# A change to a kernel

A Trainium2 kernel in Tile. Each change is traced through the code before it is run; then its result is given, and at the end why.

## The inputs

From the reference program:

~~~python
D_MODEL = 2048
BATCH = 1
SEQ = 256
DEPTH = 1
DEC_BATCH = 8
DEC_SEQ = 1
PAST_LEN = 2048
PAGE_SIZE = 128
D_MIX = 2 * D_MODEL
D_CONV_GRP = D_MIX // 4
D_SSM = D_MIX - D_CONV_GRP
HEAD_DIM = 64
N_SSM_HEADS = D_SSM // HEAD_DIM
N_SSM_GROUPS = 8
HEADS_PER_GROUP = N_SSM_HEADS // N_SSM_GROUPS
D_STATE = 128
SSM_CONV_W = 4
CONV_MOD_W = 31
CHUNK = 128
D_XBC = D_SSM + 2 * N_SSM_GROUPS * D_STATE
D_IN_PROJ = 2 * D_CONV_GRP + D_SSM + D_XBC + N_SSM_HEADS
D_FF = 5632
PLE_DIM = 256
EPS = 1e-6
kernel_name = "hymba_conformer_ssd_macaron_step"
~~~

The reference program's inputs, by name, type and shape:

~~~text
x_prompt: float32 [1, 256, 2048]
x_sample: float32 [8, 1, 2048]
state_conv_mod: float32 [1, 8, 30, 1024]
state_ssm_conv: float32 [1, 8, 3, 5120]
state_ssm: float32 [1, 8, 48, 64, 128]
p_prompt: float32 [1, 1, 256, 256]
p_sample: float32 [1, 8, 1, 256]
norm_ffn1_pre: float32 [1, 2048]
w_ffn1_gate: float32 [1, 2048, 5632]
w_ffn1_up: float32 [1, 2048, 5632]
w_ffn1_down: float32 [1, 5632, 2048]
norm_ffn1_post: float32 [1, 2048]
norm_mix_pre: float32 [1, 2048]
w_in: float32 [1, 2048, 10288]
conv_mod_w: float32 [1, 31, 1024]
conv_mod_b: float32 [1, 1024]
conv_mod_ln_g: float32 [1, 1024]
conv_mod_ln_b: float32 [1, 1024]
ssm_conv_w: float32 [1, 4, 5120]
ssm_conv_b: float32 [1, 5120]
dt_bias: float32 [1, 48]
a_log: float32 [1, 48]
d_skip: float32 [1, 48]
ssm_norm_g: float32 [1, 3072]
w_out: float32 [1, 4096, 2048]
norm_mix_post: float32 [1, 2048]
norm_ffn2_pre: float32 [1, 2048]
w_ffn2_gate: float32 [1, 2048, 5632]
w_ffn2_up: float32 [1, 2048, 5632]
w_ffn2_down: float32 [1, 5632, 2048]
norm_ffn2_post: float32 [1, 2048]
norm_ple_pre: float32 [1, 2048]
w_ple_gate: float32 [1, 2048, 2048]
w_ple_proj: float32 [1, 256, 2048]
norm_ple_post: float32 [1, 2048]
~~~

## The kernel

This version passes the check below. Parts that the changes do not touch are left out, as marked.

~~~python
from collections import deque
from contextlib import ExitStack, nullcontext
import concourse.bass as bass
import concourse.tile as tile
from concourse import mybir
from concourse._compat import with_exitstack
from concourse.masks import make_identity
F32 = mybir.dt.float32
F32R = mybir.dt.float32r
AF = mybir.ActivationFunctionType
ALU = mybir.AluOpType
AX = mybir.AxisListType
LN_EXP = "natural_log_exp_and_others"
TABLES = {
    AF.Silu: "silu_and_others", AF.Sigmoid: "sigmoid_and_others", AF.Exp: LN_EXP, AF.Ln: LN_EXP,
}
P = 128
NP_ = 256
NS = 8
T = NP_ + NS
XSTRIDE = 576
DM = 2048
KD = DM // P
FF = 5632
KF = FF // P
CM = 8
GRP = 8
HPG = 6
GAINS = (("mix_post", "ffn2_pre"), ("ffn2_post", "ple_pre"))
NH = 48
KW = 31
EPS = 1e-6
MT_A, MT_B, MT_Z, MT_X, MT_BM, MT_CM, MT_DT = 0, 8, 16, 40, 64, 72, 80
FF_CHUNKS = [(0, 16), (16, 32), (32, 44)]
FIRST_FF, FIRST_IN, FIRST_PG = 7, 8, 7
PP = (8, 12)
GLU_IN = (0, 2, 4, 6)
def _in_order():
    out = [("dt", MT_DT)]
    glu = 0
    def pair():
        nonlocal glu
        out.append(("gb", MT_B + glu))
        out.append(("ga", MT_A + glu))
        glu += 1
    for g in range(GRP):
        z = [("z", MT_Z + 3 * g + j) for j in range(3)]
        if g == 0:
            out.extend(z)
            out.append(("C", MT_CM))
        out.append(("B", MT_BM + g))
        out.append(("x", MT_X + 3 * g))
        if g and g in GLU_IN:
            pair()
        out.append(("x", MT_X + 3 * g + 1))
        if not g:
            pair()
        out.append(("x", MT_X + 3 * g + 2))
        if g + 1 < GRP:
            out.append(("C", MT_CM + g + 1))
        if g:
            out.extend(z)
    while glu < CM:
        pair()
    return out
IN_ORDER = _in_order()
def _plan():
    plan = []
    k16 = list(range(KD))
    def embed(lo, hi):
        plan.append(("pp", [0, 1], list(range(lo, hi))))
    def ffn(i):
        gu = f"gu{i}"
        for q in range(8):
            plan.append((gu, k16[2 * q : 2 * q + 2], list(range(FIRST_FF))))
        for lo, hi in FF_CHUNKS:
            for m in range(max(2 * lo, FIRST_FF), 2 * hi):
                plan.append((gu, k16, [m]))
            for m in range(KD):
                plan.append((f"dn{i}", list(range(lo, hi)), [m]))
    ffn(1)
    embed(0, PP[0])
    first = [m for _, m in IN_ORDER[:FIRST_IN]]
    for q in range(8):
        plan.append(("in", k16[2 * q : 2 * q + 2], first))
    for _, m in IN_ORDER[FIRST_IN:]:
        plan.append(("in", k16, [m]))
    for q in range(6):
        plan.append(("out", list(range(CM + 4 * q, CM + 4 * q + 4)), [0, 1, 2, 3]))
    for m in range(4, KD, 2):
        for q in range(3):
            plan.append(("out", list(range(CM + 8 * q, CM + 8 * q + 8)), [m, m + 1]))
    for m in range(0, KD, 2):
        plan.append(("out", list(range(CM)), [m, m + 1]))
    embed(PP[0], PP[1])
    ffn(2)
    embed(PP[1], KD)
    for q in range(8):
        plan.append(("pg", k16[2 * q : 2 * q + 2], list(range(FIRST_PG))))
    for m in range(FIRST_PG, KD):
        plan.append(("pg", k16, [m]))
    return plan
PLAN = _plan()
_COLS = {}
_off = 0
for _n, _w in (
    ("ffn1_pre", KD), ("ffn1_post", KD), ("mix_pre", KD), ("mix_post", KD),
    ("ffn2_pre", KD), ("ffn2_post", KD), ("ple_pre", KD), ("ple_post", KD),
    ("cmw", CM * KW), ("cmb", CM), ("lng", CM), ("lnb", CM),
    ("scw", 160), ("scb", 40), ("dsk", 24), ("sng", 24), ("dtb", 1), ("alog", 1),
):
    _COLS[_n] = (_off, _w)
    _off += _w
NV = _off
class Weights:
    AHEAD = 2
    def __init__(self, tc, pool, w):
        self.tc, self.pool, self.w = tc, pool, w
        self.at = 0
        self.done = []
        self.hold = None
        self.later = deque()
        self.own = None
    def load(self, between=(), then=(), keep=lambda ins: ins, defer=None):
        tc, nc, i = self.tc, self.tc.nc, len(self.done)
        n = len(PLAN[i][1]) * len(PLAN[i][2])
        src = self.w[i, :, : n * P].rearrange("p (n c) -> p n c", n=n)
        step = 8 if i else 4
        tiles = []
        with nullcontext() if between else tc.high_priority(offset=1000):
            for a in range(0, n, 8):
                behind = between[a // 8]() if a // 8 < len(between) else None
                m = min(8, n - a)
                own = PLAN[i][0] == "pp" and self.own
                raw, hi, lo = (
                    (own or self.pool).tile(
                        [P, 8, P], t, tag=tag, bufs=1 if own else 4, name=f"{tag}{i}_{a}"
                    )[:, :m, :]
                    for t, tag in ((F32, "wraw"), (F32R, "whi"), (F32R, "wlo"))
                )
                for c in range(0, m, step):
                    d = min(m, c + step)
                    self.dma = nc.sync.dma_start(raw[:, c:d], src[:, a + c : a + d, :])
                    def high(hi=hi[:, c:d], raw=raw[:, c:d]):
                        self.hi = nc.scalar.copy(hi, raw).ins
                    if a and defer == "second":
                        self.later.append(high)
                    else:
                        with nullcontext() if behind is None else tc.issue_after(behind):
                            high()
                    def low(lo=lo[:, c:d], raw=raw[:, c:d], hi=hi[:, c:d]):
                        self.lo = keep(
                            nc.vector.tensor_tensor(out=lo, in0=raw, in1=hi.bitcast(F32), op=ALU.subtract)
                        ).ins
                    if defer:
                        self.later.append(low)
                        continue
                    with nullcontext() if self.hold is None else tc.issue_after(self.hold):
                        low()
                if a // 8 < len(then):
                    then[a // 8]()
                tiles += [(hi[:, k, :], lo[:, k, :]) for k in range(m)]
        self.done.append(tiles)
    def flush(self, behind=None):
        with self.tc.issue_after(behind) if behind else nullcontext(), self.tc.high_priority(offset=1000):
            self.later.popleft()()
    def next(self, fill=True, defer=None, more=False):
        want = min(self.at + 1 + self.AHEAD, len(PLAN))
        while fill and len(self.done) < want:
            self.load(defer=defer)
        if more:
            self.load(defer="second")
        tiles, self.done[self.at] = self.done[self.at], None
        self.at += 1
        return tiles
@with_exitstack
def kernel_body(ctx: ExitStack, tc: tile.TileContext, a: dict):
    nc = tc.nc
    PS = bass.MemoryType.PSUM
    cpool = ctx.enter_context(tc.tile_pool(name="cpool", bufs=1))
    xpool = ctx.enter_context(tc.tile_pool(name="xpool", bufs=32))
    wpool = ctx.enter_context(tc.tile_pool(name="wpool", bufs=4))
    apool = ctx.enter_context(tc.tile_pool(name="apool", bufs=1))
    actx = ctx.enter_context(ExitStack())
    ps = ctx.enter_context(tc.tile_pool(name="ps", bufs=3, space=PS))
    acc_ps = actx.enter_context(tc.tile_pool(name="acc_ps", bufs=5, space=PS))
    dram = ctx.enter_context(tc.tile_pool(name="dram", bufs=1, space=bass.MemoryType.DRAM))
    uid = [0]
    def nm(s):
        uid[0] += 1
        return f"{s}_{uid[0]}"
    def acc_tile():
        return acc_ps.tile([P, T], F32, tag="acc", bufs=5, name=nm("acc"))
    def ps_tile(shape):
        return ps.tile(shape, F32, tag="ps", bufs=3, name=nm("ps"))
    def tmp():
        return apool.tile([P, T], F32, tag="tmp", bufs=6, name=nm("tmp"))
    def act_tile():
        t = xpool.tile([P, XSTRIDE], F32R, tag="act", bufs=32, name=nm("act"))
        return t[:, : 2 * T].rearrange("p (i t) -> p i t", i=2)
    def ytile():
        return apool.tile([P, T], F32, tag="y", bufs=16, name=nm("y"))
    def h_tile():
        return apool.tile([P, 4, T], F32, tag="h", bufs=4, name=nm("h"))
    def rtile():
        return apool.tile([P, T], F32, tag="rr", bufs=3, name=nm("rr"))
    def V(name, i=0):
        o = _COLS[name][0] + i
        return vec[:, o : o + 1]
    def tt(out, in0, in1, op, eng=None):
        return (eng or nc.vector).tensor_tensor(out=out, in0=in0, in1=in1, op=op)
    def stt(out, in0, scalar, in1, op0, op1):
        return nc.vector.scalar_tensor_tensor(
            out=out, in0=in0, scalar=scalar, in1=in1, op0=op0, op1=op1
        )
    order = {"last": None, "set": None}
    def after(ins):
        if order["last"] is not None:
            tc.add_manual_dep(
                ins, order["last"].name,
                mybir.DependencyInfo(mybir.DependencyClass.NoSync, mybir.DependencyReason.DATA),
                reason="table order",
            )
        order["last"] = ins
    def table(name):
        if order["set"] != name:
            order["set"] = name
            after(nc.scalar.preload_act_table_set(name).ins)
    def act(out, in_, func, bias=0.0, scale=1.0):
        if func in TABLES:
            table(TABLES[func])
        i = nc.scalar.activation(out=out, in_=in_, func=func, bias=bias, scale=scale)
        if func in TABLES:
            after(i.ins)
        return i
    traced = [None]
    def mm3(acc, wt, x, first, last, keep=lambda ins: ins):
        hi, lo = wt
        keep(nc.tensor.matmul(acc, hi, x[:, 0, :], start=first, stop=False))
        keep(nc.tensor.matmul(acc, hi, x[:, 1, :], start=False, stop=False))
        traced[0] = keep(nc.tensor.matmul(acc, lo, x[:, 0, :], start=False, stop=last)).ins
        return traced[0]
    def split(x, gain=None, keep=lambda ins: ins):
        t = act_tile()
        if gain is None:
            nc.scalar.copy(t[:, 0, :], x)
            tt(t[:, 1, :], x, t[:, 0, :].bitcast(F32), ALU.subtract)
        else:
            act(t[:, 0, :], x, AF.Identity, scale=gain)
            keep(stt(t[:, 1, :], x, gain, t[:, 0, :].bitcast(F32), ALU.mult, ALU.subtract))
        return t
    class SumSq:
        def __init__(self, n, tag="run", pool=None, direct=1, fast=False, eng=None, urgent=False):
            self.n, self.i, self.tag, self.pool = n, 0, tag, pool or apool
            self.eng, self.urgent = eng or nc.gpsimd, urgent
            self.direct, self.fast, self.parts = direct, fast, []
        def add(self, x, gain=1.0):
            if self.i == 0:
                self.run = self.pool.tile([P, T], F32, tag=self.tag, bufs=1, name=nm("run"))
                act(self.run, x, AF.Square, scale=gain)
                self.parts.append(self.run)
                self.i = 1
            else:
                s = tmp()
                if self.i == self.n - 1 and self.fast:
                    tt(s, x, x, ALU.mult)
                else:
                    with tc.high_priority() if self.urgent and self.i == self.n - 1 else nullcontext():
                        self.squared = act(s, x, AF.Square, scale=gain).ins
                self.add_plain(s)
        def add_plain(self, s):
            if self.i == 0:
                self.run = self.pool.tile([P, T], F32, tag=self.tag, bufs=1, name=nm("run"))
                nc.scalar.copy(self.run, s)
                self.parts.append(self.run)
            elif self.i < self.n - self.direct:
                tt(self.run, self.run, s, ALU.add, self.eng)
            else:
                self.parts.append(s)
            self.i += 1
        def total(self, behind=None, keep=lambda ins: ins, between=None):
            p = ps_tile([P, T])
            with tc.issue_after(behind) if behind is not None else nullcontext():
                for i, s in enumerate(self.parts):
                    last = i == len(self.parts) - 1
                    if last and between:
                        between()
                    keep(nc.tensor.matmul(p, ones, s, start=i == 0, stop=last))
            return p
    def rsqrt(out, x, bias=0.0, scale=1.0):
        act(out, x, AF.Ln, bias=bias, scale=scale)
        act(out, out, AF.Exp, scale=-0.5)
    def rms_scale(p, n):
        r = rtile()
        rsqrt(r, p, eps1, 1.0 / n)
        return r
    vec = cpool.tile([P, NV], F32, name="vec")
    ident = cpool.tile([P, P], F32, name="ident")
    make_identity(nc, ident)
    ones = cpool.tile([P, P], F32, name="ones")
    nc.gpsimd.memset(ones, 1.0)
    eps1 = cpool.tile([P, 1], F32, name="eps1")
    nc.gpsimd.memset(eps1, EPS)
    ws = Weights(tc, wpool, a["w"])
    h4 = [h_tile() for _ in range(4)]
    def H(k):
        return h4[k // 4][:, k % 4, :]
    bg = deque()
    def warm(n, p=None):
        p = ps_tile([P, P]) if p is None else p
        for _ in range(n):
            tc.keep_in_program_order(nc.tensor.matmul(p, ones, ident, start=True, stop=True))
        return p
    def gemm_first(xs, kts, nunits, nm=4, late=None, aside=(5, 6)):
        accs = [ps_tile([P, T]) if m in aside else acc_tile() for m in range(nm)]
        n = 0
        per = len(kts) // nunits
        for _ in range(nunits):
            w = ws.next()
            for kk in range(per):
                end = late and n == len(kts) - 1
                for m in range(nm):
                    if end and m == 3:
                        late()
                    keep = tc.keep_in_program_order if end and m else lambda ins: ins
                    mm3(accs[m], w[nm * kk + m], xs[kts[n]], n == 0, n == len(kts) - 1, keep)
                n += 1
        return accs
    def gemm_one(xs, kts, acc=None, **how):
        acc = acc_tile() if acc is None else acc
        for n, wt in enumerate(ws.next(**how)):
            mm3(acc, wt, xs[kts[n]], n == 0, n == len(kts) - 1)
        assert n == len(kts) - 1
        return acc
    def ffn(xs, sq, done, ysq, how):
        r, eq = rtile(), rtile()
        spare = []
        def scale():
            p = sq.total(keep=tc.keep_in_program_order)
            spare.append(p)
            rsqrt(r, p, eps1, 1.0 / DM)
            with tc.high_priority():
                nc.vector.tensor_scalar(
                    out=eq, in0=p, scalar1=EPS / P, scalar2=EPS * EPS * DM / P, op0=ALU.mult, op1=ALU.add
                )
        mids = {}
        def gate(pg):
            g = tmp()
            tt(g, pg, r, ALU.mult)
            act(g, g, AF.Silu)
            return g
        def mid(f, g, pu):
            p = tmp()
            tt(p, g, pu, ALU.mult)
            mids[f] = split(p)
        accs = gemm_first(xs, k16, 8, FIRST_FF, scale)
        def column(m):
            return accs[m] if m < FIRST_FF else gemm_one(xs, k16, acc=spare.pop() if spare else None)
        ys = [None] * KD
        for c, (lo, hi) in enumerate(FF_CHUNKS):
            for f in range(lo, hi):
                g = gate(column(2 * f))
                mid(f, g, column(2 * f + 1))
                if bg and f % 2 and f > 2:
                    bg.popleft()()
            end = c == len(FF_CHUNKS) - 1
            for m in range(KD):
                acc = gemm_one(mids, list(range(lo, hi)), **(how.get(m, {}) if end else {}))
                if bg and m % 8 == 4:
                    bg.popleft()()
                if c == 0:
                    ys[m] = ytile()
                    nc.scalar.copy(ys[m], acc)
                else:
                    with tc.high_priority() if m == KD - 1 else nullcontext():
                        i = tt(ys[m], ys[m], acc, ALU.add)
                if end:
                    if ws.later:
                        ws.flush(i.ins)
                    done(m, ys[m])
                    while ws.later:
                        ws.flush(ysq.squared)
                    if m == 2:
                        ysq.add_plain(eq)
            for f in range(lo, hi):
                del mids[f]
        return ys, eq
    def embed(lo, hi, out, **how):
        w = ws.next(**how)
        for m in range(lo, hi):
            acc = acc_tile()
            for i in range(2):
                mm3(acc, w[i * (hi - lo) + m - lo], pacts[i], i == 0, i == 1, tc.keep_in_program_order)
            out(m, acc)
            yield m
    def ysq_total(ysq, cols):
        return ysq.total(traced[0], tc.keep_in_program_order, lambda: next(cols))
    def ffn_scale(ysq, cols):
        rs = rtile()
        with tc.high_priority():
            rsqrt(rs, ysq_total(ysq, cols), scale=4.0 / DM)
        return rs
    def residual(k, y, rs, gain, keep=lambda ins: ins):
        t = tmp()
        keep(stt(t, y, V(gain, k), rs, ALU.mult, ALU.mult))
        keep(tt(H(k), H(k), t, ALU.add))
    k16 = list(range(KD))
    xs = []
    def load_x(k, n):
        if not k:
            nc.sync.dma_start(vec[:, :KD], a["vec"][:, :KD])
        nc.sync.dma_start(h4[k // 4][:, k % 4 : k % 4 + n, :], a["x"][:, k : k + n, :])
        xs.extend(split(H(i), V("ffn1_pre", i)) for i in range(k, k + n))
    ws.load([lambda: load_x(0, 1), lambda: load_x(1, 1)])
    rounded = [ws.hi]
    for q in range(1, 8):
        ws.load([lambda k=2 * q: load_x(k, 2)])
        rounded.append(ws.hi)
    nc.sync.dma_start(vec[:, KD:], a["vec"][:, KD:])
    both = cpool.tile([P, 2], F32, name="both")
    for i, (post, pre) in enumerate(GAINS):
        tt(both[:, i : i + 1], V(post), V(pre), ALU.mult, nc.gpsimd)
    sq = SumSq(KD, eng=nc.vector, direct=0)
    for k in range(KD):
        with tc.issue_after(rounded[min(k // 2 + 1, 7)]):
            sq.add(H(k))
    shist = cpool.tile([P, 40, NS], F32, name="shist")
    vhist = cpool.tile([P, CM, NS], F32, name="vhist")
    ectx = ctx.enter_context(ExitStack())
    ep = ectx.enter_context(tc.tile_pool(name="early", bufs=1))
    def hist_ssm():
        sst = ep.tile([P, 3, 40, NS], F32, name="sst")
        with tc.issue_after(ws.dma.ins):
            nc.sync.dma_start(a["xold"], a["sst"][:, 1:])
            nc.sync.dma_start(sst, a["sst"])
        o = _COLS["scw"][0]
        scw = vec[:, o : o + 160].rearrange("p (c k) -> p c k", k=4)
        for k in range(3):
            tt(sst[:, k], sst[:, k], scw[:, :, k].unsqueeze(2).to_broadcast([P, 40, NS]), ALU.mult, nc.gpsimd)
        tt(shist, sst[:, 0], sst[:, 1], ALU.add, nc.gpsimd)
        tt(shist, shist, sst[:, 2], ALU.add, nc.gpsimd)
    def hist_mod():
        cst = ep.tile([P, KW - 1, CM, NS], F32, name="cst")
        with tc.issue_after(ws.dma.ins):
            nc.sync.dma_start(a["cold"], a["cst"][:, 1:])
            nc.sync.dma_start(cst, a["cst"])
        o = _COLS["cmw"][0]
        cmw = vec[:, o : o + CM * KW].rearrange("p (c k) -> p c k", k=KW)
        for k in range(KW - 1):
            tt(cst[:, k], cst[:, k], cmw[:, :, k].unsqueeze(2).to_broadcast([P, CM, NS]), ALU.mult, nc.gpsimd)
            if k:
                tt(cst[:, 0], cst[:, 0], cst[:, k], ALU.add, nc.gpsimd)
        nc.gpsimd.tensor_copy(vhist, cst[:, 0])
    bg.append(hist_ssm)
    bg.append(hist_mod)
    ysq, hy, yy = (
        SumSq(n, f"run{i}", ep, urgent=not i, direct=d) for i, n, d in ((0, KD + 1, 1), (1, KD, 0), (2, KD, 1))
    )
    def done1(m, y):
        gain = V("ffn1_post", m)
        ysq.add(y)
        if m == 1:
            table(LN_EXP)
        t = ep.tile([P, T], F32, tag="hy", bufs=3, name=nm("hy"))
        stt(t, y, gain, H(m), ALU.mult, ALU.mult)
        hy.add_plain(t)
        yy.add(y, gain)
        act(y, y, AF.Identity, scale=gain)
    pacts = []
    def load_p():
        pt = act_tile().bitcast(F32)
        nc.sync.dma_start(pt, a["p"])
        pacts[:] = [split(pt[:, k, :]) for k in range(2)]
    def store_column(pool):
        t = [None]
        def out(m, acc):
            if m % 2 == 0:
                t[0] = pool.tile([P, 2, T], F32, tag="pp", bufs=3, name=nm("pp"))
            nc.scalar.copy(t[0][:, m % 2, :], acc)
            if m % 2:
                nc.sync.dma_start(pproj[:, m - 1 : m + 1, :], t[0])
        return out
    pproj = dram.tile([P, PP[1], T], F32, name="pproj")
    warm(12)
    ys, eq = ffn(xs, sq, done1, ysq, {KD - 2: dict(defer="low"), KD - 1: dict(fill=False)})
    load_p()
    cols = embed(0, PP[0], store_column(ep), fill=False)
    rs = ffn_scale(ysq, cols)
    keep_order = tc.keep_in_program_order
    q2, r = tmp(), rtile()
    with tc.high_priority():
        pyy, phy = yy.total(keep=keep_order), hy.total(keep=keep_order)
        keep_order(tt(q2, pyy, rs, ALU.mult))
        keep_order(stt(q2, phy, 2.0, q2, ALU.mult, ALU.add))
        keep_order(tt(q2, q2, rs, ALU.mult))
        keep_order(stt(q2, eq, P / EPS, q2, ALU.mult, ALU.add))
        act(r, q2, AF.Ln, scale=1.0 / DM)
        rdone = act(r, r, AF.Exp, scale=-0.5).ins
    us = []
    def update_h(k):
        t = tmp()
        keep_order(tt(t, ys[k], rs, ALU.mult))
        keep_order(tt(H(k), H(k), t, ALU.add))
    def make_u(k):
        if k:
            update_h(k)
        u, x = tmp(), act_tile()
        keep_order(stt(u, H(k), V("mix_pre", k), r, ALU.mult, ALU.mult))
        rounded.append(nc.scalar.copy(x[:, 0, :], u).ins)
        us.append((x, u))
        return rounded[-2]
    def make_low(k):
        x, u = us[k]
        keep_order(tt(x[:, 1, :], u, x[:, 0, :].bitcast(F32), ALU.subtract))
        us[k] = x
    def load_with_u(q):
        ws.load(
            [lambda i=i: make_u(2 * q + i) for i in range(2)],
            [lambda i=i: make_low(2 * q + i) for i in range(2)], keep_order,
        )
    rounded = [rdone]
    update_h(0)
    load_with_u(0)
    for _ in cols:
        pass
    for q in range(1, 8):
        load_with_u(q)
    ectx.close()
    hsave = dram.tile([P, KD, T], F32, name="hsave")
    for q in range(4):
        nc.sync.dma_start(hsave[:, 4 * q : 4 * q + 4, :], h4[q])
    mctx = ctx.enter_context(ExitStack())
    mp = mctx.enter_context(tc.tile_pool(name="mp", bufs=1))
    tri = mp.tile([P, P], F32, name="tri")
    nc.gpsimd.memset(tri, 1.0)
    nc.gpsimd.affine_select(
        out=tri, in_=tri, pattern=[[1, P]], compare_op=ALU.is_ge, fill=0.0, base=0, channel_multiplier=-1
    )
    tm = mp.tile([P, 2, 2, NH], F32, name="tm")
    acs = mp.tile([P, 2, NH], F32, name="acs")
    dte = mp.tile([P, 2, NH], F32, name="dte")
    cd = mp.tile([P, NH], F32, name="cd")
    dtp = mp.tile([P, 24, NS], F32, name="dtp")
    eap = cpool.tile([P, 24, NS], F32, name="eap")
    xds = cpool.tile([P, 24, NS], F32, name="xds")
    xos = {}
    d_dt = dram.tile([2, NH, NS], F32, name="d_dt")
    d_cs = dram.tile([NH, NP_], F32, name="d_cs")
    d_bc = dram.tile([GRP, 2, NS, P], F32, name="d_bc")
    def do_dt(acc):
        t3 = h_tile()
        xb, e, u = (t3[:NH, i, :] for i in range(3))
        act(xb, acc[:NH], AF.Identity, bias=V("dtb")[:NH])
        act(e, xb, AF.Abs)
        act(e, e, AF.Exp, scale=-1.0)
# ... lines 556 to 564 left out
        na = mp.tile([P, 1], F32, name="na")
# ... lines 566 to 571 left out
        ed = mp.tile([P, NS], F32, name="ed")
# ... lines 573 to 575 left out
    def do_sums(dta):
        cs = tmp()[:NH]
        for c in range(2):
            cols = slice(P * c, P * c + P)
            nc.vector.tensor_tensor_scan(cs[:, cols], ones[:NH], dta[:, cols], 0.0, ALU.mult, ALU.add)
        nc.scalar.dma_start(d_cs, cs[:, :NP_])
        return cs
    def do_tokens(dt, dta, cs):
        pt = ps_tile([P, 2, 3, NH])
        for c in range(2):
            for i, t in enumerate((dt, dta, cs)):
                nc.tensor.transpose(pt[:, c, i, :], t[:, P * c : P * c + P], ident[:NH, :NH])
        nc.scalar.copy(tm, pt[:, :, :2, :])
        nc.scalar.copy(acs, pt[:, :, 2, :])
        pc = ps_tile([P, 2, NH])
        for c in range(2):
            nc.tensor.matmul(pc[:, c, :], ones, tm[:, c, 1, :], start=True, stop=True)
        tt(dte, pc, acs, ALU.subtract)
        nc.scalar.copy(cd, pc[:, 1, :])
    def do_exps():
        act(dte, dte, AF.Exp)
        act(cd, cd, AF.Exp)
    def load_dt():
        with tc.issue_after(ws.dma.ins):
            for i, dst in ((0, dtp), (1, eap)):
                for q in range(2):
                    nc.sync.dma_start(
                        dst[64 * q : 64 * q + 64],
                        d_dt[i].rearrange("(j q) b -> q j b", q=2)[q].partition_broadcast(64),
                    )
    def xo_piece(i):
        g = i // 3 if i < 24 else (i - 24) % 8
        return g // 2, (i - 6 * (g // 2) if i < 24 else 6 + (i - 24) // 8 * 2 + g % 2)
    def xo_runs(q):
        return [((6 * q, 6), 0), ((24 + 2 * q, 2), 6), ((32 + 2 * q, 2), 8)]
    def do_conv(acc, i, out):
        q, e = xo_piece(i)
        if q not in xos:
            xos[q] = [mp.tile([P, 10, 3 + NS], F32, tag="xo", bufs=2, name=nm("xo")), 0]
# ... lines 615 to 620 left out
        act(out, acc, AF.Identity, bias=V("scb", i), scale=V("scw", 4 * i + 3))
# ... lines 622 to 625 left out
    outk = {}
    def keep(k, x):
        if k < CM + 16:
            outk[k] = split(x)
        else:
            outk[k] = x
    def out_tile(k):
        return tmp() if k < CM + 16 else ytile()
    vout = []
    def do_glu(i, pb, pa):
        if i < len(GLU_IN) + 2:
            v = apool.tile([P, T], F32, tag="v", bufs=2, name=nm("v"))
        else:
            v = yp.tile([P, T], F32, tag="v2", bufs=4, name=nm("v"))
        act(v, pb, AF.Exp, scale=-1.0)
        act(v, v, AF.Ln, bias=1.0)
        act(v, v, AF.Exp, scale=-1.0)
# ... lines 643 to 646 left out
        act(o, v, AF.Identity, bias=V("cmb", i), scale=V("cmw", i * KW + KW - 1))
# ... lines 648 to 655 left out
        sq = SumSq(CM, direct=0)
# ... lines 657 to 659 left out
        sq = SumSq(CM, direct=0)
# ... lines 661 to 669 left out
    def load_sums(g):
        def load(out, in_):
            if g:
                nc.sync.dma_start(out, in_)
            else:
                tc.keep_in_program_order(nc.scalar.dma_start(out, in_))
        hs = slice(HPG * g, HPG * g + HPG)
        ab = [mp.tile([P, HPG, P], F32, tag="ab", bufs=2, name=nm("ab")) for _ in range(2)]
        for c, t in enumerate(ab):
            load(t, d_cs[hs, P * c : P * c + P].partition_broadcast(P))
        ea = mp.tile([P, 3, P], F32, tag="ea", bufs=1, name=nm("ea"))
# ... lines 681 to 686 left out
    def decays(g):
        ab, ea = sums.pop(g)
        with tc.issue_after(ws.hi):
            for c, t in enumerate(ab):
                for h in range(HPG):
                    i = HPG * g + h
                    act(t[:, h, :], t[:, h, :], AF.Relu, bias=acs[:, c, i : i + 1], scale=-1.0)
                act(t, t, AF.Exp, scale=-1.0)
            act(ea, ea, AF.Exp)
        return ab, ea
    def to_memory(g, i, t):
        pr = ps_tile([P, P])
        nc.tensor.transpose(pr[:NS], t[:, NP_:], ident)
        rows = mp.tile([P, P], F32, tag="rows", bufs=1, name=nm("rows"))
        nc.scalar.copy(rows[:NS], pr[:NS])
        (nc.sync if g else nc.scalar).dma_start(d_bc[g, i], rows[:NS])
    cbcs, h0s, ychs = {}, {}, {}
    def load_cbc(g):
        cbcs[g] = mp.tile([P, NS, P], F32, tag="cbc", bufs=1, name=nm("cbc"))
        with tc.issue_after(ws.dma.ins):
            nc.sync.dma_start(cbcs[g], d_bc[g, 1].partition_broadcast(P))
    def load_state(g, j):
        h0s[g, j] = mp.tile([P, NS, P], F32, tag="h0", bufs=2, name=nm("h0"))
        with tc.issue_after(ws.dma.ins):
            nc.sync.dma_start(h0s[g, j], a["hst"][3 * g + j])
    def state_times_c(g, j):
        if not j:
            ychs[g] = mp.tile([P, 3, NS], F32, tag="ych", bufs=1, name=nm("ych"))
        h0 = h0s.pop((g, j))
        with tc.issue_after(ws.lo):
            tt(h0, h0, cbcs[g], ALU.mult)
            nc.vector.tensor_reduce(out=ychs[g][:, j, :], in_=h0, op=ALU.add, axis=AX.X)
    def decay_cb(bf, cf, ab):
        pcb = ps_tile([P, 2, P])
        for c in range(2):
            cols = slice(P * c, P * c + P)
            nc.tensor.matmul(pcb[:, c, :], bf[:, cols], cf[:, cols], start=True, stop=True)
        for c in range(2):
            cb = rtile()[:, :P]
            tt(cb, pcb[:, c, :], tri, ALU.mult)
            tt(ab[c], ab[c], cb.unsqueeze(1).to_broadcast([P, HPG, P]), ALU.mult)
    def ssd(g, bf, cf, xt, ab, ea):
# ... lines 729 to 731 left out
        for c in range(2):
# ... lines 733 to 737 left out
            t = mp.tile([P, HPG, 64], F32, tag="xdt", bufs=2, name=nm("xdt"))
# ... lines 739 to 747 left out
        for c in range(2):
            t = mp.tile([P, HPG, 64], F32, tag="xde", bufs=1, name=nm("xde"))
# ... lines 750 to 752 left out
            s = mp.tile([P, HPG, 64], F32, tag="st", bufs=2, name=nm("st"))
# ... lines 754 to 776 left out
    def ssd_samples(g, bf, cf, xt, y):
# ... lines 778 to 780 left out
        prod = mp.tile([P, NS], F32, tag="prod", bufs=1, name=nm("prod"))
        tt(prod, bf[:, NP_:], cf[:, NP_:], ALU.mult)
        pcs = ps_tile([P, NS])
        nc.tensor.matmul(pcs, ones, prod, start=True, stop=True)
        tt(xds[:, js, :], xt[:, :, NP_:], dtp[:, js, :], ALU.mult)
        tt(ych, ych, eap[:, js, :], ALU.mult)
        sy = mp.tile([P, 3, NS], F32, tag="sy", bufs=1, name=nm("sy"))
# ... lines 788 to 792 left out
    def gate_begin(g, y, zs):
        tt(y, y, zs, ALU.mult)
        sq = SumSq(3, direct=0, eng=nc.vector)
        for j in range(3):
            sq.add(y[:, j, :])
        return g, y, sq
    def gate_end(g, y, sq):
        t = tmp()
        rsqrt(t, sq.total(traced[0]), eps1, 1.0 / 384)
        for j in range(3):
            k = CM + 3 * g + j
            o = out_tile(k)
            stt(o, y[:, j, :], V("sng", 3 * g + j), t, ALU.mult, ALU.mult)
            keep(k, o)
# ... lines 807 to 809 left out
    for n, (kind, m) in enumerate(IN_ORDER):
        acc = first[n] if n < FIRST_IN else gemm_one(us, k16)
# ... lines 812 to 815 left out
        elif kind == "B":
            g = m - MT_BM
            bcs[g, 0] = mp.tile([P, T], F32, tag="b", bufs=2, name=nm("b"))
# ... lines 819 to 833 left out
        elif kind == "C":
            g = m - MT_CM
            bcs[g, 1] = mp.tile([P, T], F32, tag="c", bufs=2, name=nm("c"))
# ... lines 837 to 886 left out
        elif kind == "ga":
            do_glu(nglu, pb, acc)
            nglu += 1
            if nglu == len(GLU_IN) + 1:
# ... lines 891 to 893 left out
                yp = yctx.enter_context(tc.tile_pool(name="yp", bufs=1))
            if nglu == CM:
                bg.append(do_ln)
        for _ in range(4):
            if bg:
                bg.popleft()()
    for k in range(CM + 16, CM + 24):
        outk[k] = split(outk[k])
    ys = [None] * KD
    def out1(m, acc):
        ys[m] = ytile() if m < 8 else yp.tile([P, T], F32, tag="y2", bufs=8, name=nm("y2"))
        nc.scalar.copy(ys[m], acc)
        for _ in range(10):
            if bg:
                bg.popleft()()
    def gemm_pair(kts, **how):
        accs = [acc_tile() for _ in range(2)]
        for u in range(0, len(kts), 8):
            w = ws.next(**how)
            for m in range(2):
                for i in range(8):
                    mm3(accs[m], w[2 * i + m], outk[kts[u + i]], u + i == 0, u + i == len(kts) - 1)
        return accs
    accs = gemm_first(outk, list(range(CM, CM + 24)), 6, 4)
    for m in range(4):
        out1(m, accs[m])
    for m in range(4, KD, 2):
        accs = gemm_pair(list(range(CM, CM + 24)))
        out1(m, accs[0])
        out1(m + 1, accs[1])
    while bg:
        bg.popleft()()
    ysq = SumSq(KD, urgent=True)
    for m in range(0, KD, 2):
        accs = gemm_pair(list(range(CM)), more=m == KD - 2)
        if m < 8:
            h4[m // 2] = h_tile()
            with tc.issue_after(ws.dma.ins):
                nc.sync.dma_start(h4[m // 2], hsave[:, 2 * m : 2 * m + 4, :])
        for i in range(2):
            with tc.high_priority() if m + i == KD - 1 else nullcontext():
                added = tt(ys[m + i], ys[m + i], accs[i], ALU.add)
            ysq.add(ys[m + i])
        if m == 0:
            table(LN_EXP)
        if m == 8:
            load_p()
            ws.own = yp
    ws.flush(added.ins)
    while ws.later:
        ws.flush(ysq.squared)
    def update_input(rs, stage):
        post, pre = GAINS[stage]
        xs, sq = [], SumSq(KD, eng=nc.vector, direct=0)
        with tc.high_priority():
            t, x, u = tmp(), act_tile(), tmp()
            keep_order(stt(t, ys[0], both[:, stage : stage + 1], rs, ALU.mult, ALU.mult))
            keep_order(stt(x[:, 0, :], H(0), V(pre), t, ALU.mult, ALU.add))
            keep_order(stt(u, H(0), V(pre), t, ALU.mult, ALU.add))
            keep_order(tt(x[:, 1, :], u, x[:, 0, :].bitcast(F32), ALU.subtract))
            xs.append(x)
            for k in range(1, 5):
                residual(k % 4, ys[k % 4], rs, post, keep_order)
                if k > 1:
                    xs.append(split(H(k - 1), V(pre, k - 1), keep_order))
        for k in range(4, KD + 2):
            if k < KD:
                residual(k, ys[k], rs, post)
                xs.append(split(H(k), V(pre, k)))
            for i in (k - 2, k - 3, k - 4) if k == 4 else (k - 2,):
                sq.add(H(i))
        return xs, sq
    cols = embed(PP[0], PP[1], store_column(yp), fill=False)
    with tc.high_priority():
        rs = rms_scale(ysq_total(ysq, cols), DM)
    for _ in cols:
        pass
    xs, sq = update_input(rs, 0)
    yctx.close()
    ws.own = ctx.enter_context(tc.tile_pool(name="pw", bufs=1))
    uctx = ctx.enter_context(ExitStack())
    up = uctx.enter_context(tc.tile_pool(name="up", bufs=2))
    def update(j, bb):
        s = up.tile([P, NS, P], F32, tag="s", bufs=3, name=nm("s"))
        with tc.issue_after(ws.dma.ins):
            nc.sync.dma_start(s, a["hst"][j])
        tt(s, s, eap[:, j, :].unsqueeze(2).to_broadcast([P, NS, P]), ALU.mult, nc.gpsimd)
        for b in range(NS):
            stt(s[:, b, :], bb[:, b, :], xds[:, j, b : b + 1], s[:, b, :], ALU.mult, ALU.add)
        nc.sync.dma_start(a["nss"][j], s)
    bbs = {}
    def update_all(j):
        if j % 3 == 0:
            bbs[0] = up.tile([P, NS, P], F32, tag="bb", bufs=2, name=nm("bb"))
            with tc.issue_after(ws.dma.ins):
                nc.sync.dma_start(bbs[0], d_bc[j // 3, 0].partition_broadcast(P))
        update(j, bbs[0])
    for j in range(24):
        bg.append(lambda j=j: update_all(j))
    ysq = SumSq(KD + 1, urgent=True)
    def done2(m, y):
        ysq.add(y)
        if m == 1:
            table(LN_EXP)
        if m == 8:
            load_p()
    ys, eq = ffn(xs, sq, done2, ysq, {KD - 1: dict(more=True)})
    assert not bg
    uctx.close()
    gp = ctx.enter_context(tc.tile_pool(name="gp", bufs=1))
    e4 = [gp.tile([P, 4, T], F32, tag="e4", bufs=4, name=nm("e4")) for _ in range(4)]
    cols = embed(PP[1], KD, lambda m, acc: nc.scalar.copy(e4[m // 4][:, m % 4, :], acc), fill=False)
    rs = ffn_scale(ysq, cols)
    for _ in cols:
        pass
    xs, sq = update_input(rs, 1)
    r = rtile()
    esq = SumSq(KD, fast=True)
    spare = []
    def scale():
        spare.append(sq.total(keep=keep_order))
        rsqrt(r, spare[0], eps1, 1.0 / DM)
    accs = gemm_first(xs, k16, 8, FIRST_PG, scale)
    for m in range(KD):
        if m % 4 == 0 and m < PP[1]:
            with tc.issue_after(ws.dma.ins):
                nc.sync.dma_start(e4[m // 4], pproj[:, m : m + 4, :])
        e = e4[m // 4][:, m % 4, :]
        acc = accs[m] if m < FIRST_PG else gemm_one(xs, k16, acc=spare.pop() if spare else None)
        t = tmp()
        tt(t, acc, r, ALU.mult)
        act(t, t, AF.Sigmoid)
        tt(e, e, t, ALU.mult)
        esq.add(e)
        if m < KD - 1:
            act(e, e, AF.Identity, scale=V("ple_post", m))
    actx.close()
    tps = ctx.enter_context(tc.tile_pool(name="tps", bufs=1, space=PS))
    sums = []
    def begin_sum():
        if len(sums) < len(TAIL_TENSOR):
            p = tps.tile([P, T], F32, tag="sum", bufs=3, name=nm("sum"))
            k = TAIL_TENSOR[len(sums)]
            tc.keep_in_program_order(nc.tensor.matmul(p, ident, H(k), start=True, stop=False))
            sums.append(p)
    def begin_sums():
        for _ in range(2):
            begin_sum()
    total = esq.total(keep=keep_order, between=begin_sums)
    begin_sums()
    rp = ps_tile([P, T])
    rs = rtile()
    act(rs, total, AF.Ln, bias=eps1, scale=1.0 / DM)
    act(rp, rs, AF.Exp, scale=-0.5)
    last = act(rs, rs, AF.Exp, scale=-0.5).ins
    e = e4[-1][:, 3, :]
    with tc.issue_after(last):
        act(e, e, AF.Identity, scale=V("ple_post", KD - 1))
    def pair(t, k, n):
        return t[k // 4][:, k % 4 : k % 4 + n, :]
    def rows(r, n):
        return r.unsqueeze(1).to_broadcast([P, n, T])
    def store(k, n):
        nc.sync.dma_start(a["y"][:, k : k + n, :], pair(h4, k, n))
# ... lines 1058 to 1062 left out
    for k, n in TAIL_VECTOR:
# ... lines 1064 to 1074 left out
        t = tps.tile([P, 2, 512], F32, tag="prod", bufs=1, name=nm("prod"))[:, :n, :T]
# ... lines 1076 to 1078 left out
TAIL_VECTOR = [(0, 2), (2, 1), (3, 1), (4, 2), (6, 2), (8, 2), (10, 1), (11, 1)]
TAIL_TENSOR = [0, 1, 2, 4, 5, 6, 7]
TAIL_GENERAL = [(12, 2), (14, 2)]
_OUTS = [
# ... lines 1083 to 1090 left out
def _tiles(m):
    k, n = m.shape
    return m.reshape(k // P, P, n // P, P)
def _feat(v):
    return v.reshape(v.shape[0] // P, P, *v.shape[1:]).swapaxes(0, 1)
# ... lines 1096 to 1108 left out
    mats["pp"] = _tiles(g["w_ple_proj"])
# ... lines 1110 to 1114 left out
    xs = np.concatenate([np.asarray(inp["x_prompt"])[0], np.asarray(inp["x_sample"])[:, 0]], axis=0)
    ps = np.concatenate([g["p_prompt"][0], g["p_sample"][:, 0]], axis=0)
    vec = np.zeros((P, NV), f32)
    def put(name, v):
        o, n = _COLS[name]
        vec[: v.shape[0], o : o + n] = v.reshape(v.shape[0], n)
# ... lines 1121 to 1143 left out
def build(arrays):
    import concourse.bacc as bacc
    nc = bacc.Bacc("TRN2", target_bir_lowering=False, num_devices=1)
    aps = {}
    for name, v in arrays.items():
        aps[name] = nc.dram_tensor(f"in_{name}", v.shape, mybir.dt.from_np(v.dtype), kind="ExternalInput").ap()
    for name, shape in _OUTS:
        aps[name] = nc.dram_tensor(f"out_{name}", shape, F32, kind="ExternalOutput").ap()
    with tile.TileContext(nc, schedule_with_timeline_sim=True) as tc:
        kernel_body(tc, aps)
    return nc
# ... lines 1155 to 1174 left out
def kernel(**inputs):
    from concourse.bass_utils import run_bass_kernel_spmd
    arrays = layout(inputs)
    nc = build(arrays)
    r = run_bass_kernel_spmd(nc, [{f"in_{k}": v for k, v in arrays.items()}], core_ids=[0])
    return collect({n: r.results[0][f"out_{n}"] for n, _ in _OUTS})
~~~

## The check

Each version is built for the chip and then run in the instruction-level simulator with its race detector on. The run must end, and the outputs must be finite and agree with the reference within bounds. A version can fail by a data race, a semaphore race, a deadlock, NaN or inf, wrong values, a read of memory that it has not written, or a refusal by the build. The simulator fills memory that was never written with NaN and refuses most reads of bytes that still belong to an earlier tile. Tile gives a tile its slot at its first write; tiles of one tag take their slots in the order in which the code first writes them, while other ready work may be reordered; a deadlock over slots is found when the kernel is built.

## Change 1, to the kernel above

~~~diff
--- before.py
+++ after.py
@@ -33,7 +33,7 @@
 MT_A, MT_B, MT_Z, MT_X, MT_BM, MT_CM, MT_DT = 0, 8, 16, 40, 64, 72, 80
 FF_CHUNKS = [(0, 16), (16, 32), (32, 44)]
 FIRST_FF, FIRST_IN, FIRST_PG = 7, 8, 7
-PP = (8, 12)
+HANDOVER = (4, 11)
 GLU_IN = (0, 2, 4, 6)
 def _in_order():
     out = [("dt", MT_DT)]
@@ -67,8 +67,6 @@
 def _plan():
     plan = []
     k16 = list(range(KD))
-    def embed(lo, hi):
-        plan.append(("pp", [0, 1], list(range(lo, hi))))
     def ffn(i):
         gu = f"gu{i}"
         for q in range(8):
@@ -79,7 +77,8 @@
             for m in range(KD):
                 plan.append((f"dn{i}", list(range(lo, hi)), [m]))
     ffn(1)
-    embed(0, PP[0])
+    for q in range(2):
+        plan.append(("pp", [0, 1], list(range(8 * q, 8 * q + 8))))
     first = [m for _, m in IN_ORDER[:FIRST_IN]]
     for q in range(8):
         plan.append(("in", k16[2 * q : 2 * q + 2], first))
@@ -92,9 +91,7 @@
             plan.append(("out", list(range(CM + 8 * q, CM + 8 * q + 8)), [m, m + 1]))
     for m in range(0, KD, 2):
         plan.append(("out", list(range(CM)), [m, m + 1]))
-    embed(PP[0], PP[1])
     ffn(2)
-    embed(PP[1], KD)
     for q in range(8):
         plan.append(("pg", k16[2 * q : 2 * q + 2], list(range(FIRST_PG))))
     for m in range(FIRST_PG, KD):
@@ -120,7 +117,6 @@
         self.done = []
         self.hold = None
         self.later = deque()
-        self.own = None
     def load(self, between=(), then=(), keep=lambda ins: ins, defer=None):
         tc, nc, i = self.tc, self.tc.nc, len(self.done)
         n = len(PLAN[i][1]) * len(PLAN[i][2])
@@ -131,12 +127,9 @@
             for a in range(0, n, 8):
                 behind = between[a // 8]() if a // 8 < len(between) else None
                 m = min(8, n - a)
-                own = PLAN[i][0] == "pp" and self.own
                 raw, hi, lo = (
-                    (own or self.pool).tile(
-                        [P, 8, P], t, tag=tag, bufs=1 if own else 4, name=f"{tag}{i}_{a}"
-                    )[:, :m, :]
-                    for t, tag in ((F32, "wraw"), (F32R, "whi"), (F32R, "wlo"))
+                    self.pool.tile([P, 8, P], t, tag=tag, bufs=bufs, name=f"{tag}{i}_{a}")[:, :m, :]
+                    for t, tag, bufs in ((F32, "wraw", 4), (F32R, "whi", 4), (F32R, "wlo", 4))
                 )
                 for c in range(0, m, step):
                     d = min(m, c + step)
@@ -254,10 +247,10 @@
             self.n, self.i, self.tag, self.pool = n, 0, tag, pool or apool
             self.eng, self.urgent = eng or nc.gpsimd, urgent
             self.direct, self.fast, self.parts = direct, fast, []
-        def add(self, x, gain=1.0):
+        def add(self, x):
             if self.i == 0:
                 self.run = self.pool.tile([P, T], F32, tag=self.tag, bufs=1, name=nm("run"))
-                act(self.run, x, AF.Square, scale=gain)
+                act(self.run, x, AF.Square)
                 self.parts.append(self.run)
                 self.i = 1
             else:
@@ -266,7 +259,7 @@
                     tt(s, x, x, ALU.mult)
                 else:
                     with tc.high_priority() if self.urgent and self.i == self.n - 1 else nullcontext():
-                        self.squared = act(s, x, AF.Square, scale=gain).ins
+                        self.squared = act(s, x, AF.Square).ins
                 self.add_plain(s)
         def add_plain(self, s):
             if self.i == 0:
@@ -278,14 +271,20 @@
             else:
                 self.parts.append(s)
             self.i += 1
-        def total(self, behind=None, keep=lambda ins: ins, between=None):
+        def total(self, behind=None, idle=(0, 0), keep=lambda ins: ins, between=None):
+            d = ps_tile([P, P]) if idle[0] else None
             p = ps_tile([P, T])
             with tc.issue_after(behind) if behind is not None else nullcontext():
                 for i, s in enumerate(self.parts):
                     last = i == len(self.parts) - 1
+                    if last and idle[0]:
+                        warm(idle[0], d)
                     if last and between:
                         between()
-                    keep(nc.tensor.matmul(p, ones, s, start=i == 0, stop=last))
+                    m = keep(nc.tensor.matmul(p, ones, s, start=i == 0, stop=last))
+            if idle[1]:
+                tc.keep_in_program_order(m)
+                warm(idle[1], d)
             return p
     def rsqrt(out, x, bias=0.0, scale=1.0):
         act(out, x, AF.Ln, bias=bias, scale=scale)
@@ -380,25 +379,17 @@
                     done(m, ys[m])
                     while ws.later:
                         ws.flush(ysq.squared)
-                    if m == 2:
+                    if m == 2 and ysq.n > KD:
                         ysq.add_plain(eq)
             for f in range(lo, hi):
                 del mids[f]
         return ys, eq
-    def embed(lo, hi, out, **how):
-        w = ws.next(**how)
-        for m in range(lo, hi):
-            acc = acc_tile()
-            for i in range(2):
-                mm3(acc, w[i * (hi - lo) + m - lo], pacts[i], i == 0, i == 1, tc.keep_in_program_order)
-            out(m, acc)
-            yield m
-    def ysq_total(ysq, cols):
-        return ysq.total(traced[0], tc.keep_in_program_order, lambda: next(cols))
-    def ffn_scale(ysq, cols):
+    def ffn_scale(ysq, eq, idle=(0, 0)):
+        if idle[0] == 0:
+            ysq.parts.insert(0, eq)
         rs = rtile()
         with tc.high_priority():
-            rsqrt(rs, ysq_total(ysq, cols), scale=4.0 / DM)
+            rsqrt(rs, ysq.total(idle=idle), scale=4.0 / DM)
         return rs
     def residual(k, y, rs, gain, keep=lambda ins: ins):
         t = tmp()
@@ -420,7 +411,7 @@
     both = cpool.tile([P, 2], F32, name="both")
     for i, (post, pre) in enumerate(GAINS):
         tt(both[:, i : i + 1], V(post), V(pre), ALU.mult, nc.gpsimd)
-    sq = SumSq(KD, eng=nc.vector, direct=0)
+    sq = SumSq(KD, eng=nc.vector)
     for k in range(KD):
         with tc.issue_after(rounded[min(k // 2 + 1, 7)]):
             sq.add(H(k))
@@ -453,43 +444,29 @@
         nc.gpsimd.tensor_copy(vhist, cst[:, 0])
     bg.append(hist_ssm)
     bg.append(hist_mod)
-    ysq, hy, yy = (
-        SumSq(n, f"run{i}", ep, urgent=not i, direct=d) for i, n, d in ((0, KD + 1, 1), (1, KD, 0), (2, KD, 1))
-    )
+    ysq, hy, yy = (SumSq(KD, f"run{i}", ep, urgent=not i) for i in range(3))
     def done1(m, y):
-        gain = V("ffn1_post", m)
         ysq.add(y)
         if m == 1:
             table(LN_EXP)
+        act(y, y, AF.Identity, scale=V("ffn1_post", m))
         t = ep.tile([P, T], F32, tag="hy", bufs=3, name=nm("hy"))
-        stt(t, y, gain, H(m), ALU.mult, ALU.mult)
+        tt(t, H(m), y, ALU.mult)
         hy.add_plain(t)
-        yy.add(y, gain)
-        act(y, y, AF.Identity, scale=gain)
+        yy.add(y)
     pacts = []
     def load_p():
         pt = act_tile().bitcast(F32)
         nc.sync.dma_start(pt, a["p"])
-        pacts[:] = [split(pt[:, k, :]) for k in range(2)]
-    def store_column(pool):
-        t = [None]
-        def out(m, acc):
-            if m % 2 == 0:
-                t[0] = pool.tile([P, 2, T], F32, tag="pp", bufs=3, name=nm("pp"))
-            nc.scalar.copy(t[0][:, m % 2, :], acc)
-            if m % 2:
-                nc.sync.dma_start(pproj[:, m - 1 : m + 1, :], t[0])
-        return out
-    pproj = dram.tile([P, PP[1], T], F32, name="pproj")
+        pacts.extend(split(pt[:, k, :]) for k in range(2))
     warm(12)
-    ys, eq = ffn(xs, sq, done1, ysq, {KD - 2: dict(defer="low"), KD - 1: dict(fill=False)})
+    ys, eq = ffn(xs, sq, done1, ysq, {})
     load_p()
-    cols = embed(0, PP[0], store_column(ep), fill=False)
-    rs = ffn_scale(ysq, cols)
+    rs = ffn_scale(ysq, eq)
     keep_order = tc.keep_in_program_order
     q2, r = tmp(), rtile()
     with tc.high_priority():
-        pyy, phy = yy.total(keep=keep_order), hy.total(keep=keep_order)
+        pyy, phy = yy.total(), hy.total()
         keep_order(tt(q2, pyy, rs, ALU.mult))
         keep_order(stt(q2, phy, 2.0, q2, ALU.mult, ALU.add))
         keep_order(tt(q2, q2, rs, ALU.mult))
@@ -521,8 +498,18 @@
     rounded = [rdone]
     update_h(0)
     load_with_u(0)
-    for _ in cols:
-        pass
+    pproj = dram.tile([P, KD, T], F32, name="pproj")
+    for q in range(2):
+        w = ws.next(fill=False)
+        for m in range(8):
+            acc = acc_tile()
+            mm3(acc, w[m], pacts[0], True, False)
+            mm3(acc, w[8 + m], pacts[1], False, True)
+            if m % 2 == 0:
+                t = ep.tile([P, 2, T], F32, tag="pp", bufs=4, name=nm("pp"))
+            nc.scalar.copy(t[:, m % 2, :], acc)
+            if m % 2:
+                nc.sync.dma_start(pproj[:, 8 * q + m - 1 : 8 * q + m + 1, :], t)
     for q in range(1, 8):
         load_with_u(q)
     ectx.close()
@@ -925,7 +912,7 @@
         bg.popleft()()
     ysq = SumSq(KD, urgent=True)
     for m in range(0, KD, 2):
-        accs = gemm_pair(list(range(CM)), more=m == KD - 2)
+        accs = gemm_pair(list(range(CM)), defer="second" if m == KD - 2 else None)
         if m < 8:
             h4[m // 2] = h_tile()
             with tc.issue_after(ws.dma.ins):
@@ -936,9 +923,6 @@
             ysq.add(ys[m + i])
         if m == 0:
             table(LN_EXP)
-        if m == 8:
-            load_p()
-            ws.own = yp
     ws.flush(added.ins)
     while ws.later:
         ws.flush(ysq.squared)
@@ -963,14 +947,10 @@
             for i in (k - 2, k - 3, k - 4) if k == 4 else (k - 2,):
                 sq.add(H(i))
         return xs, sq
-    cols = embed(PP[0], PP[1], store_column(yp), fill=False)
     with tc.high_priority():
-        rs = rms_scale(ysq_total(ysq, cols), DM)
-    for _ in cols:
-        pass
+        rs = rms_scale(ysq.total(idle=HANDOVER), DM)
     xs, sq = update_input(rs, 0)
     yctx.close()
-    ws.own = ctx.enter_context(tc.tile_pool(name="pw", bufs=1))
     uctx = ctx.enter_context(ExitStack())
     up = uctx.enter_context(tc.tile_pool(name="up", bufs=2))
     def update(j, bb):
@@ -995,17 +975,10 @@
         ysq.add(y)
         if m == 1:
             table(LN_EXP)
-        if m == 8:
-            load_p()
-    ys, eq = ffn(xs, sq, done2, ysq, {KD - 1: dict(more=True)})
+    ys, eq = ffn(xs, sq, done2, ysq, {KD - 1: dict(defer="second")})
     assert not bg
     uctx.close()
-    gp = ctx.enter_context(tc.tile_pool(name="gp", bufs=1))
-    e4 = [gp.tile([P, 4, T], F32, tag="e4", bufs=4, name=nm("e4")) for _ in range(4)]
-    cols = embed(PP[1], KD, lambda m, acc: nc.scalar.copy(e4[m // 4][:, m % 4, :], acc), fill=False)
-    rs = ffn_scale(ysq, cols)
-    for _ in cols:
-        pass
+    rs = ffn_scale(ysq, eq, HANDOVER)
     xs, sq = update_input(rs, 1)
     r = rtile()
     esq = SumSq(KD, fast=True)
@@ -1014,11 +987,14 @@
         spare.append(sq.total(keep=keep_order))
         rsqrt(r, spare[0], eps1, 1.0 / DM)
     accs = gemm_first(xs, k16, 8, FIRST_PG, scale)
+    gp = ctx.enter_context(tc.tile_pool(name="gp", bufs=1))
+    e4 = []
     for m in range(KD):
-        if m % 4 == 0 and m < PP[1]:
+        if m % 4 == 0:
+            e4.append(gp.tile([P, 4, T], F32, tag="e4", bufs=4, name=nm("e4")))
             with tc.issue_after(ws.dma.ins):
-                nc.sync.dma_start(e4[m // 4], pproj[:, m : m + 4, :])
-        e = e4[m // 4][:, m % 4, :]
+                nc.sync.dma_start(e4[-1], pproj[:, m : m + 4, :])
+        e = e4[-1][:, m % 4, :]
         acc = accs[m] if m < FIRST_PG else gemm_one(xs, k16, acc=spare.pop() if spare else None)
         t = tmp()
         tt(t, acc, r, ALU.mult)
~~~

### Trace

1. Hunks in order.
 - `PP` goes and `HANDOVER = (4, 11)` comes.
 - `_plan` has two "pp" units of 16 blocks after ffn(1), and none later.
 - `Weights` loses `own`; the tags `wraw`, `whi` and `wlo` keep 4 slots.
 - `SumSq.add` loses `gain`; `total` gains `idle` and a scratch PSUM tile `d` of tag `ps`.
 - `ffn` adds `eq` only when `ysq.n > KD`; `ffn_scale` may insert it into `parts`.
 - The first `sq` and ffn1's three sums take `direct=1`.
 - `done1` scales `y` before forming `hy` and `yy`.
 - `load_p` runs once; `pproj` is [P, 16, T], filled after `load_with_u(0)` through tag `pp` with 4 slots.
 - The last `out` pair and the last ffn2 column use `defer="second"`.
 - Pool `gp` and the tiles `e4` move after `gemm_first`.

2. Unit numbering. Let p be the index of the first "pp" unit. The last dn1 column has `self.at` = p-1, so `want` = p+2 and units p and p+1 are loaded when it returns. `load_with_u(0)` then loads p+2, which is "in" 0. The two `ws.next(fill=False)` calls take p and p+1, both present. `load_with_u(1..7)` load p+3 to p+9, and the mixer starts at p+2. The indices line up. The packing of `a["w"]` is in `layout`, partly left out; `src` here expects the plan's unit order.

3. Block order within a unit. The entry is `("pp", [0, 1], 8 columns)`. The old code indexed `i * (hi - lo) + m - lo`; the new one uses `w[m]` and `w[8 + m]`, the same with width 8. Stores cover `8 * q + m - 1 : 8 * q + m + 1` for odd m: 0:2 on the first trip, 6:8 at q=0, m=7, and 14:16 last. All 16 columns are written before any e4 load reads them, under the one DRAM tile `pproj`, whose accesses are tracked.

4. Can weight slots deadlock? Units p and p+1 each take two slots of each tag, filling all four. In 0 needs p's slots, yet its load is coded before p's matmuls. Its `low` is in the DVE kept chain: u0, low, make_low(0), u1, and so on. That chain stalls until p's matmuls finish. Those matmuls need p's hi/lo, made by unchained instructions; `pacts`, whose split in `load_p` is coded earlier and unchained; and an `acc` slot, freed by `nc.scalar.copy(t[:, m % 2, :], acc)`, also unchained. Nothing there waits on the stalled chain, and `tc.issue_after(behind)` binds only in 0's own high copies. In 1 takes p+1's slots likewise. In 2 needs in 0's matmuls, which read only `us[0]` and `us[1]`, earlier in the chain. No cycle forms.

5. Other slots around this block. The 16 pp accumulators come before the mixer's in tag order and depend on units p and p+1 and on `pacts`. Five slots turn over as ACT copies. Tag `pp` has four tiles for eight pairs; the fifth waits for the first store, whose source is complete. `pt` and the two `pacts` use three act slots, with 12 last mids and 16 us: 31 of 32 even if all lived at once.

6. SBUF growth. `ep` gains one tile of 2·264·4 = 2112 bytes. Visible totals per partition: xpool 73728, wpool 49152, apool 46464, cpool under 7200, ep 26304 (sst 3840, cst 7680, hy 3168, runs 3168, pp 8448). That is under 202,900 against about 212,992, so roughly 10 KB spare. Of the later pools, `yp` shrinks and `pw` goes.

7. Is `eq` counted exactly once? In ffn1 `ysq.n` is 16, so the m == 2 branch is skipped and `ysq.parts.insert(0, eq)` adds it, since `idle[0]` is 0. Parts become eq, run, last square; start falls on eq, stop on the last. In ffn2 `SumSq(KD + 1)` makes 17 > 16, so eq joins at m = 2 and `idle[0]` = 4 prevents a second insertion. Counts: ffn1 has 16 adds, the last at i = 15 = n-1; ffn2 has 17, the last at i = 16. Both leave two stored parts and mark the last as urgent.

8. The algebra of `done1`. Before: t = y·gain·H, and square with scale gain. After: y is multiplied by gain in place after `ysq.add(y)`, then t = H·y and `yy.add(y)` squares the scaled y. Values match up to rounding. `update_h` still receives scaled ys. The in-place write after a read of `y` is a tracked WAR. `hy`, `yy` and `ysq` totals hold one extra direct part each: a tmp, or one of three hy tiles. They are freed by matmuls that need no later tmp, so the six tmp slots cannot close a loop. The first `sq` also holds one tmp until `scale`; no tmp is requested in between.

9. The idle matmuls. `d` and `p` are both tag `ps`; with 5 acc plus 3 ps, all 8 banks are allotted and none added. In `total`, part 0 writes p first, then `warm(4, d)` writes d, then the last part, then 11 more on d. Does d disturb p's open group? The Trainium skill's PSUM page limits a `first_mm` clear to the bank holding the output, and d is padded to another bank. Could the kept order block? Chain: warm 4, m, warm 11; m waits only for the last square, which does not depend on d. `m` is the instruction returned by the identity `keep`, a valid argument to `keep_in_program_order`. d is written in full and never read, as the startup `warm(12)` tile is. By the transition the spare and aside ps tiles have their readers coded, so two slots come free.

10. Deferred weights. At the last ffn2 column `next(defer="second")` loads one unit, pg 1: 14 blocks in halves of 8 and 6. The first high is emitted; `later` holds low0, high1, low1. `ws.flush(i.ins)` emits low0 and the `while` loop the other two, before `gemm_first` reads them. The mixer's last pair does the same with gu2's second unit, flushed after the loop by `added.ins` and `ysq.squared`. The unit before each was loaded undeferred one call earlier. Every block has a writer before its reader.

11. Moved and removed names. `e4` is appended at m = 0, 4, 8, 12; each tile is filled from `pproj` columns m to m+3 before `e4[-1]` is read, and the tail's `e4[-1][:, 3, :]` is column 15. `gp` opens after `uctx.close()`, in space whose old users are tracked. No printed line still names `PP`, `own`, `embed`, `store_column` or a `gain` for `add`. `do_ln` is partly left out, so how it calls `total` is unseen; the printed positional call `sq.total(traced[0])` still binds to `behind`.

12. Weighing: the riskiest new access is in 0's load into slots of the first pp unit while its kept DVE chain waits. It is closed by the unchained `mm3(acc, w[m], pacts[0], True, False)`, whose inputs all precede that chain. The sums, slots and PSUM banks closed as well. The forecast is that the version should pass, with the unseen callers the remaining doubt.

Verdict before the run: it passes the check (chance of passing: 91 in 100).

### Result

The version passed the check. It also gave the right result on a Trainium2 chip.

## Why change 1 passed

A near version deadlocked:

~~~text
DeadlockException: Deadlock detected!
Tile whi392_0_27424 (needed by I-27427, InstTensorCopy from kernel.py::148) is waiting for a slot of tag 'whi' of pool 'wpool' (bufs=4); all of that tag's slots are held by whi390_0_27359, whi390_8_27365, whi391_0_27412, whi391_8_27418.
Tile wraw394_0_27756 (needed by I-27759, InstDMACopy from kernel.py::146) is waiting for a slot of tag 'wraw' of pool 'wpool' (bufs=4); all of that tag's slots are held by wraw392_0_27423, wraw392_8_27428, wraw393_0_27702, wraw393_8_27708.
If the tiles on a line above must be live at the same time, raise bufs= for their tag or give some of them another tag.
  line 1189, in kernel: nc = build(arrays)
[cut]
~~~

From that version to this one (the hunks that bear on the fault; 14 others are left out):

~~~diff
--- before.py
+++ after.py
@@ -35,5 +34,5 @@
 FF_CHUNKS = [(0, 16), (16, 32), (32, 44)]
 FIRST_FF, FIRST_IN, FIRST_PG = 7, 8, 7
-PP = (12, 16)
+HANDOVER = (4, 11)
 GLU_IN = (0, 2, 4, 6)
 def _in_order():
@@ -69,7 +68,4 @@
     plan = []
     k16 = list(range(KD))
-    def embed(lo, hi):
-        if lo < hi:
-            plan.append(("pp", [0, 1], list(range(lo, hi))))
     def ffn(i):
         gu = f"gu{i}"
@@ -96,7 +92,5 @@
     for m in range(0, KD, 2):
         plan.append(("out", list(range(CM)), [m, m + 1]))
-    embed(PP[0], PP[1])
     ffn(2)
-    embed(PP[1], KD)
     for q in range(8):
         plan.append(("pg", k16[2 * q : 2 * q + 2], list(range(FIRST_PG))))
@@ -135,10 +128,7 @@
                 behind = between[a // 8]() if a // 8 < len(between) else None
                 m = min(8, n - a)
-                own = PLAN[i][0] == "pp" and self.own
                 raw, hi, lo = (
-                    (own or self.pool).tile(
-                        [P, 8, P], t, tag=tag, bufs=1 if own else 4, name=f"{tag}{i}_{a}"
-                    )[:, :m, :]
-                    for t, tag in ((F32, "wraw"), (F32R, "whi"), (F32R, "wlo"))
+                    self.pool.tile([P, 8, P], t, tag=tag, bufs=bufs, name=f"{tag}{i}_{a}")[:, :m, :]
+                    for t, tag, bufs in ((F32, "wraw", 4), (F32R, "whi", 4), (F32R, "wlo", 4))
                 )
                 for c in range(0, m, step):
@@ -1004,17 +976,8 @@
         if m == 1:
             table(LN_EXP)
-        if m == 8:
-            load_p()
-    ys, eq = ffn(xs, sq, done2, ysq, {KD - 1: dict(more=True)})
+    ys, eq = ffn(xs, sq, done2, ysq, {KD - 1: dict(defer="second")})
     assert not bg
     uctx.close()
-    gp = ctx.enter_context(tc.tile_pool(name="gp", bufs=1))
-    e4 = [gp.tile([P, 4, T], F32, tag="e4", bufs=4, name=nm("e4")) for _ in range(4)]
-    cols = embed(PP[1], KD, lambda m, acc: nc.scalar.copy(e4[m // 4][:, m % 4, :], acc), fill=False)
-    rs = ffn_scale(ysq, cols)
-    for _ in cols:
-        pass
-    if PP[1] == KD:
-        warm(11)
+    rs = ffn_scale(ysq, eq, HANDOVER)
     xs, sq = update_input(rs, 1)
     r = rtile()
~~~

The place easiest to break is the handover to the "pg" units: each of the first eight has 14 blocks, so two slots per tag, and `wpool` has four. Counting the near version's plan with two "pp" units after `ffn(1)`, as in this version (its own lines there are not printed), 390, 391 and 392 are its first three "pg" units. With its `PP = (12, 16)`, `embed(PP[1], KD)` planned nothing, so at this handover no unit could go to the `own` pool. Yet `{KD - 1: dict(more=True)}` loaded 391 by the fill and 392 on top, before the ffn2 totals and `update_input`. The message shows exactly that: 390 and 391 hold all four `whi`, `whi392_0` waits, and 392 and 393 then hold `wraw` against 394. Which edge kept unit 390's matmuls from freeing their slots is not in the part of the message shown.

In the earlier passing kernel `embed(PP[1], KD)` did plan a unit, which `own = PLAN[i][0] == "pp" and self.own` put in another pool, leaving two units in `wpool`.

Here `{KD - 1: dict(defer="second")}` adds no extra unit: the fill stops at `self.at + 1 + self.AHEAD`, so two "pg" units fill the four slots. The third is first loaded inside `gemm_first`, coded after `update_input`. That tiles of one tag are written in code order comes from the stated rule; the slot count comes from code and message.

The trace in hindsight. Step 4 decided the ffn1 side: two 16-block units fill four slots, and the unchained pp matmuls free them. Step 10 correctly found that the last ffn2 column "loads one unit, pg 1", but did not count slots there, the place where the near version deadlocked; that is the gap in its reasons. The pass settles the unseen `do_ln` caller of step 11 and the `layout` order of step 2, which rested on left-out lines, and that the pools of step 6 fit. The chip run gave the right result too.

To carry over. When a change alters how many weight units are prefetched before a phase handover, or which pool holds one of them, count the slots per tag of all units loaded before the code that lets the first be consumed.
